# A change to a kernel

A Trainium2 kernel in raw Bass. Each change is traced through the code before it is run; then its result is given, and at the end why.

## The inputs

From the reference program:

~~~python
D_MODEL = 2048
BATCH = 1
SEQ = 256
DEPTH = 1
CHUNK = 64
N_META = 16
HEAD_DIM = 128
SB_HEADS = 8
FOX_HEADS = 8
SB_WIDTH = SB_HEADS * HEAD_DIM
FOX_WIDTH = FOX_HEADS * HEAD_DIM
MIX_WIDTH = SB_WIDTH + FOX_WIDTH
C_IN = 3 * SB_WIDTH + 4 * FOX_WIDTH + FOX_HEADS
Q_BLOCK = 128
PEER_HEADS = 8
PEER_TOPK = 16
N_KEYS = 128
N_EXPERTS = N_KEYS * N_KEYS
D_KEY = 256
PEER_BLOCK = 128
EPS = 1e-6
N_ATTN_HEADS = 8
ATTN_WIDTH = N_ATTN_HEADS * HEAD_DIM
MOBA_BLOCK = 256
MOBA_TOPK = 3
Q_CHUNK = 32
ROPE_THETA = 10000.0
SSM_WIDTH = D_MODEL // 2
SSM_GROUP = 16
SSM_GROUPS = SSM_WIDTH // SSM_GROUP
SSM_STATE = 64
FFN_HIDDEN = 5632
CONV_WIDTH = 3
N_BRANCHES = 2
N_MOD = 6
IN_WIDTH = 3 * ATTN_WIDTH + SSM_WIDTH + N_BRANCHES * D_MODEL
NEG_INF = -1e30
_drawn_inputs = setup_inputs
def setup_inputs(seed=0):
    out = dict(first_inputs(seed))
    for name, value in second_inputs(seed + 1).items():
        if name != "x":
            out[name + "_2"] = value
    return out
def setup_inputs(seed=0):
    import zlib
    import numpy as np
    out = dict(_drawn_inputs(seed))
    spreads = {}
    factors = {'fox_q_gain': 4.75,
     'fox_k_gain': 5.353,
     'sb_out_gain': 2.991,
     'fox_out_gain': 4.491,
     'norm_ffn': 2.714,
     'b_mod_2': 7.94,
     'norm1_g_2': 8.0,
     'q_norm_g_2': 8.0,
     'k_norm_g_2': 8.0,
     'ssm_lambda_re_2': 64.0,
     'ssm_lambda_im_2': 64.0,
     'ssm_log_dt_2': 64.0,
     'ssm_b_re_2': 64.0,
     'ssm_b_im_2': 64.0,
     'ssm_c_re_2': 64.0,
     'ssm_c_im_2': 64.0,
     'w_glu_2': 3.336,
     'b_glu_2': 196.793,
     'norm2_g_2': 8.0,
     'conv_b_2': 33.473}
    for name, (base, spread) in spreads.items():
        noise = np.random.default_rng([zlib.crc32(name.encode()), seed]).standard_normal(out[name].shape)
        drawn = base * np.exp(spread * noise) if base else spread * noise
        out[name] = __import__('jax').numpy.asarray(drawn.astype(out[name].dtype))
    for name, factor in factors.items():
        out[name] = (out[name] * factor).astype(out[name].dtype)
    return out
~~~

## The kernel

This version passes the check below. Parts that the changes do not touch are left out, as marked.

~~~python
from contextlib import ExitStack, contextmanager
import numpy as np
import concourse.bass as bass
from concourse import mybir
F32 = mybir.dt.float32
F32R = mybir.dt.float32r
BF16 = mybir.dt.bfloat16
I32 = mybir.dt.int32
U32 = mybir.dt.uint32
ALU = mybir.AluOpType
ACT = mybir.ActivationFunctionType
AX = mybir.AxisListType
P = 128
SEQ = 256
META = 16
KEYS = META + SEQ
D = 2048
KC = D // P
HEADS = 8
# ... lines 20 to 30 left out
N_MOD = 6
MOD_FIRST = 3
MOD_RING = 4
# ... lines 34 to 45 left out
STREAM = [("w_in", 112), ("w_out", 32), ("w_query", 32), ("peer_u", 256), ("peer_v", 256), ("w_in_2", 128),
          ("w_glu", 8), ("w_attn_br", 16), ("w_ssm_br", 16), ("w_out_2", 32), ("w_up", 176), ("w_down", 88)]
# ... lines 48 to 53 left out
SPLITS = {"h": 4, "merged": 8, "h2": 12, "h3": 16, "ys0": 17, "ya": 18, "ys": 20, "m2": 24, "h4": 28}
# ... lines 55 to 57 left out
    def link(self, ins):
        ins.then_inc(self.sem, 1)
        self.done += 1
        self.eng.wait_ge(self.sem, self.turn + self.done)
# ... lines 62 to 75 left out
def build(nc, d, out):
    ctx = ExitStack()
    with ctx:
# ... lines 79 to 82 left out
        at = -(-nc.sbuf_base // 32) * 32
        arena = sb("arena", [P, 2 * KC * KEYS])
        hhi = nc.alloc_sbuf_tensor_at("hhi", [P, KC, KEYS], F32R, offset=at)
        hlo = nc.alloc_sbuf_tensor_at("hlo", [P, KC, KEYS], F32R, offset=at + KC * KEYS * 4)
        def split_view(name, offset, rows, row, wide):
            lead = offset % 32 // 4
            whole = nc.alloc_sbuf_tensor_at(name, [P, lead + rows * row], F32R, offset=offset - 4 * lead)
            return whole[:, lead:lead + rows * row].rearrange("p (a b) -> p a b", a=rows)[:, :, 0:wide]
# ... lines 91 to 96 stand in the diff
        ya_hi, ya_lo = parts("ya_parts", 8, 192)
        at_hi, at_lo = parts("at_parts", 8, 8 * SEQ * 4 + 192)
        mg_hi, mg_lo = parts("mg_parts", 8, 8 * SEQ * 4 + 192)
# ... lines 100 to 105 stand in the diff
        at_big = -(-nc.sbuf_base // 32) * 32
        big = sb("big", [P, 128 * SEQ])
        ident = sb("ident", [P, P])
        ones = sb("ones", [P, P])
# ... lines 110 to 120 left out
        mod = sb("mod", [P, N_MOD * KC])
# ... lines 122 to 124 left out
        ev_first = [nc.alloc_sbuf_tensor_at("ev_first" + part, [P, SEQ], F32R, offset=at_rstd + k * KEYS * 4)
                    for k, part in enumerate(("_hi", "_lo"))]
# ... lines 127 to 137 left out
        PS = ctx.enter_context(nc.psum_tensor("PS", [P, 8, 512], F32))
# ... lines 139 to 155 left out
        xT = region(X1, KC, KEYS)
        x2 = region(128 * SEQ - KC * SEQ, KC, SEQ)
# ... lines 158 to 169 left out
        neg_wide = [region(18944 + KEYS * k, KEYS) for k in range(2)]
        seen = late[:, 0:416]
        modacc = region(19968, MOD_EARLY, D)
        modring = region(24320, MOD_RING, D)
        modring_mid, modmid = region(16 * KEYS, 2, D), region(12592, D)
        ask_hi = split_view("ask_hi", at_big + 4 * 8496, KC, SEQ, SEQ)
# ... lines 176 to 181 stand in the diff
        TAIL = 88
        qx = region(TAIL * SEQ, 16, SEQ)
        sx = region((TAIL + 16) * SEQ, 2, 16, N_SUB)
        T0 = (TAIL + 32) * SEQ
# ... lines 186 to 207 left out
        s5_cos = [region(B2 + 5120 + 2048 * k, 4, SEQ) for k in range(2)]
        turned = [bst.rearrange("p a b c -> p (a b c)").rearrange("p (a b) -> p a b", a=2), region(B2, 2, SEQ)]
        a2_vn = [region(B2 + 1024 + 2560 * k, 2, SEQ) for k in range(2)]
        a2_p = [region(B2 + 1536 + 2560 * k, 2, 2, SEQ) for k in range(2)]
# ... lines 212 to 217 stand in the diff
        mtmp = region(B2 + 2048, 2, SEQ)
        h2b = region(B2 + 2560, KC, SEQ)
        sqb = region(B2 + 6656, KC, SEQ)
        acc_t = region(0, 2, D)
        act = region(0, FC, SEQ)
        early = split_view("early", at_big + 4 * (24 * SEQ + 20), 2 * KC, 320, 320).rearrange("p (h c) w -> p h c w", h=2)
        cva = region(B2, SEQ)
# ... lines 225 to 229 left out
        quarters_used = sem("quarters_used")
# ... lines 231 to 233 left out
        banks_free = sem("banks_free")
# ... lines 235 to 273 left out
        row_ready, best_ready, best_exp, picks_done = (sem("pk_" + n) for n in "row best exp done".split())
# ... lines 275 to 294 left out
        def _(sp):
# ... lines 296 to 299 left out
            for name, halves in STREAM:
                with sp.Fori(0, halves // RING) as g:
# ... lines 302 to 304 left out
            for q in range(4):
                sp.wait_ge(y_ready, q + 1)
                sp.dma_start(out[:, 4 * q:4 * q + 4, :], x2[:, 4 * q:4 * q + 4, :]).then_inc(y_out, 16)
# ... lines 308 to 425 left out
        def _(pe):
            CUT = 240
            def three(out, hi, lo, rhi, rlo, start, stop, cut=False, **more):
                pe.matmul(out, hi, rhi, start=start, stop=False, **more)
                if cut:
                    pe.matmul(out[:, 0:CUT], hi, rlo[:, 0:CUT], start=False, stop=False, **more)
                    pe.matmul(out[:, CUT:], hi, rlo[:, CUT:], start=False, stop=False, **more)
# ... lines 433 to 438 stand in the diff
                    dense_turn(name, chunk0, width, first, inputs=inputs)
                    first += 1
                with pe.Fori(first, n) as g:
                    dense_turn(name, chunk0, width, g, cuts=cuts)
# ... lines 443 to 447 left out
            def head_sums(of, width, bank):
                for i in range(4):
                    for q in range(4):
                        o = width - of[4 * i + q].shape[-1]
                        last = pe.matmul(PS[32 * q:32 * q + 32, bank, o:width], onecol[:, 31 - i:63 - i], of[4 * i + q],
                                         start=i == 0, stop=i == 3)
                last.then_inc(head_sum, 1)
            def spread_of(n):
                row = 32 * (n % 4) + n // 4
                return ident[:, row:row + 1].to_broadcast([P, P])
            def head_spread(n, bank, of):
                pe.wait_ge(head_rstd, 1)
                pe.matmul(PS[:, bank, 0:of.shape[-1]], spread_of(n), of,
                          start=True, stop=True).then_inc(head_wide, 1)
            def dense_turn(name, chunk0, width, g, after=None, inputs=None, halves=None, shift=0, tiles=None, cuts=()):
                h0_ = FIRST[name]
                if True:
                    for c in range(4):
                        pe.wait_ge(banks_free, g * 4 + (chunk0 + c + 1))
                        for half in range(2):
                            for kc in range(8):
                                if kc % 4 == 0:
                                    pe.wait_ge(lo_ready, g * 16 + 2 * (RING + h0_ + 2 * c + half) + kc // 4 + 1)
                                    if inputs is not None and c == 0:
                                        pe.wait_ge(in_ready, inputs + 2 * half + kc // 4 + 1)
# ... lines 473 to 478 stand in the diff
                                if kc % 4 == 3:
                                    last.then_inc(quarters_used, 1)
                        if after is not None:
                            after(c)
            def dense_step(name, chunk0, c, inputs=None, width=SEQ, cut=False):
                h0_ = FIRST[name]
                hi, lo = (t[:, :, KEYS - width:] for t in (hhi, hlo)) if name == "w_in" else (in_hi_, in_lo_)
                pe.wait_ge(banks_free, 4 + chunk0 + c - 1)
                for half in range(2):
                    for kc in range(8):
# ... lines 489 to 492 left out
                        at_ = slice(kc * P, (kc + 1) * P)
                        last = three(PS[:, c % 2, 0:width], whi[:, half, at_], wlo[:, half, at_],
                                     hi[:, half * 8 + kc, :], lo[:, half * 8 + kc, :],
                                     half == 0 and kc == 0, half == 1 and kc == 7, cut and half == 0 and kc == 3)
                        if kc % 4 == 3:
                            last.then_inc(quarters_used, 1)
            def dense_half(name, chunk0, hi, lo, cuts=()):
                h0_ = FIRST[name]
                with pe.Fori(0, dict(STREAM)[name] // 8) as g:
                    for c in range(8):
                        pe.wait_ge(banks_free, g * 8 + (chunk0 + c + 1))
                        for kc in range(8):
                            if kc % 4 == 0:
                                pe.wait_ge(lo_ready, g * 16 + 2 * (RING + h0_ + c) + kc // 4 + 1)
                            at_ = slice(kc * P, (kc + 1) * P)
                            last = three(PS[:, (c + 2) % 4, 0:SEQ], whi[:, c % 2, at_], wlo[:, c % 2, at_],
                                         hi[:, kc, :], lo[:, kc, :], kc == 0, kc == 7, c in cuts and kc == 3)
                            if kc % 4 == 3:
                                last.then_inc(quarters_used, 1)
            def spread(name, turns, staged):
                h0_ = FIRST[name]
                def body(g, opening, cut):
                    for b in range(4):
                        pe.wait_ge(stage_lo, g * 4 + (staged + b + 1))
                        for half in range(2):
                            if opening and b == 0 and half == 1:
                                pe.wait_ge(banks_free, 4 + 336 + 2 * FC)
                            for m in range(8):
# ... lines 521 to 523 left out
                                at_ = slice(m * P, (m + 1) * P)
                                last = three(PS[:, (mm // 2 + 4) % 8, (mm % 2) * SEQ:(mm % 2 + 1) * SEQ], whi[:, half, at_],
                                             wlo[:, half, at_], dn_hi[:, b % 2, :], dn_lo[:, b % 2, :],
                                             opening and b == 0 and mm % 2 == 0, False, cut and b == 1 and mm == 5,
                                             skip_group_check=True)
                                if m % 4 == 3:
                                    last.then_inc(quarters_used, 1)
# ... lines 531 to 535 left out
            def spread_tokens(name, turns, staged, cuts):
                h0_ = FIRST[name]
                def body(g, opening, cut=False):
                    for b in range(4):
                        opens = opening and b == 0
                        e_hi, e_lo = ev_first if opens else (ev_hi[:, b % 2, :], ev_lo[:, b % 2, :])
                        pe.wait_ge(stage_lo, g * 4 + (staged + b + 1))
                        for half in range(2):
                            if opens:
                                pe.wait_ge(banks_free, 4 + 88 + N_SUB - 2 + 2 * half)
                            for q in range(2):
                                pe.wait_ge(lo_ready, g * 16 + 2 * (RING + h0_ + 2 * b + half) + q + 1)
                                for t in range(2):
                                    o_ = slice(t * P, (t + 1) * P)
                                    for side in range(2):
                                        bank = PS[:, t * 4 + half * 2 + q, side * SEQ:(side + 1) * SEQ]
                                        at_ = slice((2 * q + side) * SEQ, (2 * q + side + 1) * SEQ)
                                        pe.matmul(bank, e_hi[:, o_], whi[:, half, at_], start=opens and side == 0,
                                                  stop=False, skip_group_check=True)
                                        if cut and b == 1 and half == 0 and q == 1 and t == 0 and side == 0:
                                            for part in (slice(0, CUT), slice(CUT, SEQ)):
                                                pe.matmul(bank[:, part], e_hi[:, o_],
                                                          wlo[:, half, (2 * q + side) * SEQ + part.start:(2 * q + side) * SEQ + part.stop],
                                                          start=False, stop=False, skip_group_check=True)
                                        else:
                                            pe.matmul(bank, e_hi[:, o_], wlo[:, half, at_], start=False, stop=False,
                                                      skip_group_check=True)
                                        last = pe.matmul(bank, e_lo[:, o_], whi[:, half, at_], start=False,
                                                         stop=False, skip_group_check=True)
                                last.then_inc(quarters_used, 1)
                body(0, True)
                for at, until in zip((0,) + cuts, cuts + (turns,)):
# ... lines 568 to 571 left out
            def mod_sum_rows(acc, count, bank):
                for i in range(count // 4):
                    for q in range(4):
                        n = count // 4 * q + i
                        last = pe.matmul(PS[32 * q:32 * q + 32, bank, 0:P], onecol[:, 31 - i:63 - i], acc[:, n * P:(n + 1) * P],
                                         start=i == 0, stop=i == count // 4 - 1)
                last.then_inc(mod_rowed, 1)
            def mod_turn(turn, bank):
                pe.wait_ge(mod_kept, turn)
                pe.transpose(PS[:, bank, P:2 * P], mod_rows, ident[:, :]).then_inc(mod_summed, 1)
            def keep_warm(n, bank):
                for _ in range(n):
                    pe.matmul(PS[:, bank, 0:P], ones[:, :], ones[:, :], start=True, stop=True)
# ... lines 585 to 607 left out
            def fox_weights_turned(h):
# ... lines 609 to 611 left out
                for k, at_ in enumerate((META, second + META, second + META + P)):
                    pe.transpose(PS[:, 2, k * P:(k + 1) * P], fox_P[:, at_:at_ + P], ident[:, :])
                for t, at_ in enumerate((0, second)):
                    last = pe.transpose(PS[0:META, 3, t * P:(t + 1) * P], fox_P[:, at_:at_ + META], ident[:, :])
# ... lines 616 to 628 left out
            def sb_scores(h):
                pe.wait_ge(banks_free, 4 + 24 + 3 * h + 2)
                pe.wait_ge(sb_logw, h)
                for j, (a, b, q) in enumerate(Z):
                    last = pe.matmul(PS[:, 5, a:b], sb_k[:, h % 2, j * P:(j + 1) * P], sb_q[:, h % 2, q:SEQ], start=True, stop=True)
                last.then_inc(sb_z, 1)
            def sb_later(h):
                pe.wait_ge(sb_log, h + 1)
                for j, (a, b, q) in enumerate(Z):
# ... lines 638 to 648 left out
            def sb_values(h):
# ... lines 650 to 652 left out
                for j, (a, b, q) in enumerate(Z):
# ... lines 654 to 709 left out
                dense_step("w_in", 0, c, 0 if c == 0 else None, SEQ if narrow(c) else KEYS)
                beside_in(c)
            pe.wait_ge(modw_used, MOD_EARLY * KC + MOD_RING)
            keep_warm(10, 6)
# ... lines 714 to 728 stand in the diff
                    mod_sum_rows(modacc.rearrange("p a b -> p (a b)"), MOD_EARLY * KC, 6)
                if n == 3:
                    mod_turn(1, 6)
            def squares_after(c):
                if c == 0:
                    sum_squares(sq0[:, :, META:], squares_mid, added_mid)
            asked = ((ask_hi[:, 0:8, :], ask_lo[:, 0:8, :]), (ask_hi[:, 8:, :], ask_lo[:, 8:, :]))
            dense_turn("w_query", 72, SEQ, 0, squares_after, None, asked, tiles=ask_low, cuts=(1,))
# ... lines 737 to 752 left out
            dense_turn("peer_u", 88, SEQ, 0, mod_after, SPLITS["merged"], cuts=(1,))
            dense("peer_u", 88, SEQ, (1, 17), cuts=(1,))
            mod_turn(2, 7)
            dense("peer_u", 88, SEQ, (17, 18), cuts=(1,))
# ... lines 757 to 786 left out
            def read_out(n):
# ... lines 788 to 790 left out
                for k, (part, of) in enumerate(((0, ta), (2, tb), (1, q_), (1, p))):
# ... lines 792 to 861 left out
            pe.wait_ge(in_ready, SPLITS["ys0"])
            dense_half("w_glu", 280, ysh, ysl, cuts=(1,))
            pe.wait_ge(in_ready, SPLITS["ya"])
            dense_half("w_attn_br", 288, at_hi, at_lo, cuts=(1,))
            pe.wait_ge(in_ready, SPLITS["ys"])
# ... lines 867 to 873 stand in the diff
                    half = kc // 8
                    if kc % 4 == 0:
                        pe.wait_ge(lo_ready, 2 * (RING + FIRST["w_up"] + 8 * g + 2 * c + half) + kc // 4 % 2 + 1)
                    if g == 0 and c == 0 and (kc == 0 or kc >= 12):
                        pe.wait_ge(early_lo, max(kc + 2, 13))
                    at_ = slice(kc % 8 * P, (kc % 8 + 1) * P)
                    last = three(PS[:, c, 0:SEQ + 2], whi[:, half, at_], wlo[:, half, at_], early[:, 0, kc, 0:SEQ + 2],
                                 early[:, 1, kc, 0:SEQ + 2], kc == 0, kc == KC - 1)
                    if kc % 4 == 3:
                        last.then_inc(quarters_used, 1)
# ... lines 884 to 888 left out
            dense_turn("w_up", 336, SEQ, EARLY // 4, inputs=SPLITS["m2"], cuts=(1,))
# ... lines 890 to 892 left out
        def _(sc):
            s = Steps(sc, act_steps)
            f = sc.activation
            def split(g, first, n):
                for k in range(2):
                    m = first + n + k
                    sc.wait_ge(raw_in[m % RING], g * 32 + 16 * (m // RING + 1))
                    for q in range(2):
                        sc.wait_ge(quarters_used, g * 16 + (2 * m + q + 1))
                        f(whi[:, m % PAIRS, quarter(q)], raw[:, m % RING, quarter(q)], ACT.Copy).then_inc(hi_ready, 1)
            def copy_out(name, chunk0, tiles, at, dst, func, width):
                with sc.Fori(0, tiles // 4) as g:
                    for k in range(4):
                        split(g, FIRST[name] + 2 * at, 2 * k + 2)
                        sc.wait_ge(quarters_used, g * 16 + 2 * (PAIRS + FIRST[name] + 2 * (at + k + 1)))
                        f(dst(g * 4 + (at + k)), PS[:, k, 0:width], func).then_inc(banks_free, 1)
            def copy_squares(name, dst, squares_to, width, turns=(0, 4)):
                with sc.Fori(*turns) as g:
                    for k in range(4):
                        split(g, FIRST[name], 2 * k + 2)
                        sc.wait_ge(quarters_used, g * 16 + 2 * (PAIRS + FIRST[name] + 2 * (k + 1)))
# ... lines 914 to 922 left out
            def split_input(n, src, base, group, o, shift=None):
                for k in range(src.shape[1] // group):
                    sc.wait_ge(in_f32, n + k + 1)
                    if shift is not None:
                        for c in range(base + k * group, base + (k + 1) * group):
                            i = f(in_hi_[:, c, :], src[:, c - base, :], ACT.Identity, bias=shift(c))
                        i.then_inc(in_hi, 1)
                        continue
                    f((hhi if o == 0 else at_hi)[:, base + k * group:base + (k + 1) * group, :], src[:, k * group:(k + 1) * group, :],
                      ACT.Copy).then_inc(in_hi, 1)
            def spread_in(name, turns, of, staged, last, lead=0, of_lead=None, beside=None):
                def body(g, end, of, to=None):
                    for k in range(4):
                        if not (end and k == 3):
                            sc.wait_ge(quarters_used, g * 16 + 2 * (PAIRS + FIRST[name] + 2 * k))
                            if name == "peer_v":
                                sc.wait_ge(gated, g * 4 + (k + 2))
                            f((ev_hi if name == "peer_v" else dn_hi)[:, (k + 1) % 2, :], to if to is not None and k == 3 else of(g * 4 + (k + 1)),
# ... lines 941 to 943 left out
                if lead:
                    with sc.Fori(0, lead - 1) as g:
                        body(g, False, of_lead)
                    body(lead - 1, False, of_lead, of(4 * lead))
                    sc.wait_ge(stage_lo, 4 * lead)
                    sc.dma_start(x2[:, :, :], d["x1"]).then_inc(x1_back, 16)
                if beside is not None:
                    for g in range(lead, 9):
                        body(g, False, of)
                        beside(g)
                    lead = 9
                with sc.Fori(lead, turns - 1) as g:
# ... lines 956 to 963 left out
            for m in range(2):
                sc.wait_ge(raw_in[m], 16)
                sc.wait_ge(quarters_used, 2 * m + 2)
                f(whi[:, m, :], raw[:, m, :], ACT.Copy).then_inc(hi_ready, 2)
# ... lines 968 to 971 left out
            def split_quarter(m, q):
                if q == 0:
                    sc.wait_ge(raw_in[m % RING], 16 * (m // RING + 1))
                sc.wait_ge(quarters_used, 2 * m + q + 1)
                f(whi[:, m % PAIRS, quarter(q)], raw[:, m % RING, quarter(q)], ACT.Copy).then_inc(hi_ready, 1)
# ... lines 977 to 979 left out
            def beside_in(c):
# ... lines 981 to 996 left out
                if c == 34:
                    sc.wait_ge(modw_used, MOD_EARLY * KC + MOD_RING)
                    sc.dma_start(xT[:, :, :], d["x"]).then_inc(x0_again, 16)
# ... lines 1000 to 1043 left out
                if c == 53:
                    sc.wait_ge(in_f32, SPLITS["h"] + 1)
                    f(fox_hi[:, 0:4, :], fox_y[:, 0:4, :], ACT.Copy).then_inc(in_hi, 1)
                    sc.wait_ge(mvar, 2)
                    f(rstd[:, 1, 0:SEQ], rstd[:, 1, 0:SEQ], ACT.Sqrt).then_inc(mrstd, 1)
            for c in range(56):
# ... lines 1050 to 1052 left out
                else:
                    split_half(112)
                    sc.wait_ge(in_f32, SPLITS["h"] + 3)
                    f(fox_hi[:, 4:7, :], fox_y[:, 4:7, :], ACT.Copy).then_inc(in_hi, 1)
                    sc.wait_ge(quarters_used, 2 * (PAIRS + 2 * 55 + 1))
                    f(sb_hi, sb_y, ACT.Copy).then_inc(in_hi, 1)
                sc.wait_ge(quarters_used, 2 * (PAIRS + 2 * (c + 1)))
# ... lines 1060 to 1077 left out
            f(fox_hi[:, 7, :], fox_y[:, 7, :], ACT.Copy).then_inc(in_hi, 1)
            split_half(113)
            for c in range(KC):
                split(0, FIRST["w_out"], 2 * c + 2)
                sc.wait_ge(banks_free, 4 + 56 + c + 1)
                f(ask_hi[:, c, :], xT[:, c, META:], ACT.Copy, scale=vecs[:, V_FFN + c:V_FFN + c + 1]).then_inc(ask_high, 1)
                f(sq0[:, c, META:], xT[:, c, META:], ACT.Square).then_inc(squares_mid, 1)
            sc.dma_start(d["x1"], xT[:, :, META:]).then_inc(x1_saved, 16)
            def high_tiles(k):
                sc.wait_ge(in_f32, SPLITS["merged"] + k + 1)
                f(tok_hi[:, 4 * k:4 * k + 4, :], hm[:, 4 * k:4 * k + 4, :], ACT.Copy).then_inc(in_hi, 1)
# ... lines 1089 to 1101 left out
            def gelus(g, start, k):
                split(g, FIRST["peer_u"] + 2 * start, 2 * k + 2)
                sc.wait_ge(quarters_used, g * 16 + 2 * (PAIRS + FIRST["peer_u"] + 2 * (start + k + 1)))
# ... lines 1105 to 1145 left out
            for q in range(4):
                sc.wait_ge(quarters_used, 2 * (PAIRS + FIRST["w_in_2"]) - 3 + q)
                f(acc_t[:, 0, q * 512:(q + 1) * 512], PS[:, q, :], ACT.Copy).then_inc(acc_copied_a, 1)
            for q in range(4):
                sc.wait_ge(x2_ready, q + 1)
                f(sqb[:, 4 * q:4 * q + 4, :], x2[:, 4 * q:4 * q + 4, :], ACT.Square).then_inc(squares_pv, 1)
# ... lines 1152 to 1209 left out
            for c in range(64):
# ... lines 1211 to 1216 left out
                sc.wait_ge(quarters_used, 2 * (PAIRS + FIRST["w_in_2"] + 2 * (c + 1)))
# ... lines 1218 to 1230 left out
            for k in range(8):
                if k % 2 == 0:
                    split(0, FIRST["w_glu"], k + 2)
                sc.wait_ge(quarters_used, 2 * (PAIRS + FIRST["w_glu"] + k + 1))
# ... lines 1235 to 1238 left out
            for k in range(16):
# ... lines 1240 to 1244 left out
                if k in (4, 5):
                    part = slice(4 * (k - 4), 4 * (k - 4) + 4)
                    sc.wait_ge(in_f32, SPLITS["ya"] + k - 3)
                    f(ya_hi[:, part, :], p2[:, 24 + 4 * (k - 4):28 + 4 * (k - 4), :], ACT.Copy).then_inc(in_hi, 1)
# ... lines 1249 to 1258 left out
            f(early[:, 0, :, SEQ:SEQ + 2], mod[:, 48:64].unsqueeze(2).to_broadcast([P, KC, 2]), ACT.Copy).then_inc(early_hi, 1)
            for c in range(KC):
                split(0, FIRST["w_out_2"], 2 * c + 2)
                sc.wait_ge(banks_free, 4 + 320 + c + 1)
                f(early[:, 0, c, 0:SEQ], x2[:, c, :], ACT.Copy, scale=gmod[:, c:c + 1]).then_inc(early_hi, 1)
                f(sqb[:, c, :], x2[:, c, :], ACT.Square).then_inc(squares_end, 1)
# ... lines 1265 to 1279 left out
            for c in range(EARLY + 4):
# ... lines 1281 to 1289 left out
                for t in tiles_at(c):
                    sc.wait_ge(plain_tile, t + 1)
                    f(up_hi[:, t, :], h2b[:, t, :], ACT.Identity, bias=mod[:, 48 + t:49 + t]).then_inc(high_tile, 1)
# ... lines 1293 to 1295 left out
            sc.wait_ge(quarters_used, 2 * (PAIRS + FIRST["w_up"] + 2 * (EARLY + 4)))
            pre(EARLY + 3)
            silu(EARLY + 3)
            def up_turn(g, end=False):
                for k in range(4):
                    if end and k == 3:
                        sc.wait_ge(quarters_used, 2 * (PAIRS + FIRST["w_down"] - 2) + 1)
                        f(dn_hi[:, 0, :], act[:, 0, :], ACT.Copy).then_inc(stage_hi, 1)
                    split(g, FIRST["w_up"], 2 * k + 2)
                    sc.wait_ge(quarters_used, g * 16 + 2 * (PAIRS + FIRST["w_up"] + 2 * (k + 1)))
# ... lines 1306 to 1317 left out
        def _(dv):
# ... lines 1319 to 1324 left out
            def split(g, first, n):
                for k in range(2):
                    m = first + n + k
                    for q in range(2):
                        dv.wait_ge(hi_ready, g * 16 + (2 * m + q + 1))
                        dv.tensor_tensor(wlo[:, m % PAIRS, quarter(q)], raw[:, m % RING, quarter(q)],
                                         whi[:, m % PAIRS, quarter(q)], ALU.subtract).then_inc(lo_ready, 1)
# ... lines 1332 to 1400 left out
            def head_scale(n, bank, of, gain):
                dv.wait_ge(head_wide, n + 1)
                dv.scalar_tensor_tensor(of, of, gain, PS[:, bank, 0:of.shape[-1]], ALU.mult, ALU.mult).then_inc(qk_ready, 1)
# ... lines 1404 to 1413 left out
            dv.memset(gmod[:, 15:16], 0.0).then_inc(quarters_used, 2 * PAIRS)
            dv.memset(small[:, 27:28], 0.0).then_inc(banks_free, 4)
            dv.memset(small[:, 28:29], 0.0).then_inc(modw_used, MOD_RING)
            for n, one in enumerate((s5_gel, ma_free, ma_free, rot_done, act_ready)):
# ... lines 1418 to 1428 left out
            def keep_mod_rows(turn, bank):
                dv.wait_ge(mod_rowed, turn)
                dv.tensor_copy(mod_rows, PS[:, bank, 0:P]).then_inc(mod_kept, 1)
            def add_mod(first, count, bank):
                by_four = lambda v: v.rearrange("p (q r) -> p q r", q=4)
                return dv.tensor_tensor(by_four(mod[:, first:first + count]), by_four(PS[:, bank, P:2 * P])[:, :, 0:count // 4],
                                        by_four(vecs[:, V_BMOD + first:V_BMOD + first + count]), ALU.add)
            dv.wait_ge(c_ready, 1)
            def accumulate(part, kc, acc, row):
                dv.wait_ge(modw_in[kc % MOD_RING], part * (KC // MOD_RING * 16) + (kc // MOD_RING + 1) * 16)
                dv.wait_ge(modw_used, part * KC + (kc + MOD_RING))
                if kc == 0:
                    i = dv.tensor_scalar(acc, row, small[:, 8:9], None, ALU.mult)
                else:
                    i = dv.scalar_tensor_tensor(acc, row, small[:, 8 + kc:9 + kc], acc, ALU.mult, ALU.add)
                i.then_inc(modw_used, 1)
            def split_quarter(m, q):
                dv.wait_ge(hi_ready, 2 * m + q + 1)
                dv.tensor_tensor(wlo[:, m % PAIRS, quarter(q)], raw[:, m % RING, quarter(q)],
                                 whi[:, m % PAIRS, quarter(q)], ALU.subtract).then_inc(lo_ready, 1)
# ... lines 1449 to 1484 left out
            def beside_in(c):
# ... lines 1486 to 1488 left out
                if c == 3:
                    dv.wait_ge(flog, 1)
                    for q in range(4):
                        rows = slice(32 * q, 32 * q + HEADS)
                        dv.tensor_copy(rstd[rows, 1, 0:KEYS], PS[rows, 5, 0:KEYS]).then_inc(flog_kept, 1)
# ... lines 1494 to 1546 left out
                if c in (54, 55):
                    if c == 54:
                        dv.wait_ge(in_hi, SPLITS["h"] + 1)
                        dv.tensor_tensor(fox_lo[:, 0:4, :], fox_y[:, 0:4, :], fox_hi[:, 0:4, :], ALU.subtract).then_inc(in_ready, 1)
# ... lines 1551 to 1563 left out
            dv.tensor_tensor(fox_lo[:, 4:7, :], fox_y[:, 4:7, :], fox_hi[:, 4:7, :], ALU.subtract)
            dv.wait_ge(in_hi, SPLITS["h"] + 3)
            dv.tensor_tensor(sb_lo, sb_y, sb_hi, ALU.subtract)
# ... lines 1567 to 1569 left out
            dv.tensor_tensor(fox_lo[:, 7, :], fox_y[:, 7, :], fox_hi[:, 7, :], ALU.subtract).then_inc(in_ready, 3)
            split_half(113)
            dv.wait_ge(x0_again, 16)
            def ask_low_tile(c):
                dv.wait_ge(ask_high, c + 1)
                dv.scalar_tensor_tensor(ask_lo[:, c, :], xT[:, c, META:], vec(V_FFN + c), ask_hi[:, c, :],
                                        ALU.mult, ALU.subtract).then_inc(ask_low, 1)
            for c in range(KC):
                if c == 2:
                    keep_mod_rows(1, 6)
                split_half(FIRST["w_out"] + 2 * c + 2)
                if c > 0:
# ... lines 1582 to 1588 stand in the diff
            dv.wait_ge(banks_free, 4 + 72)
            ask_low_tile(KC - 1)
            def low_tiles(k):
                dv.wait_ge(in_hi, SPLITS["merged"] + k + 1)
                tiles = slice(4 * k, 4 * k + 4)
                dv.tensor_tensor(tok_lo[:, tiles, :], hm[:, tiles, :], tok_hi[:, tiles, :], ALU.subtract).then_inc(in_ready, 1)
            def plain_tiles(k):
                for c in range(4 * k, 4 * k + 4):
                    i = dv.scalar_tensor_tensor(hm[:, c, :], xT[:, c, META:], vec(V_FFN + c), rstd[:, 0, 0:SEQ], ALU.mult, ALU.mult)
                i.then_inc(in_f32, 1)
            for c in range(KC):
# ... lines 1600 to 1616 left out
                for n in (() if c == 0 else (0, 1) if c == 1 else (c,)):
                    dv.wait_ge(quarters_used, 2 * (PAIRS + FIRST["w_query"] + 2 * (n + 1)))
                    dv.tensor_tensor(qx[:, n, :], PS[:, n % 4, 0:SEQ], rstd[:, 0, 0:SEQ], ALU.mult).then_inc(banks_free, 1)
            v1, v2, vb = (small_t[:, k, :] for k in range(3))
            def low(u, n):
                m, q = FIRST["peer_u"] + 2 + n // 2, n % 2
                dv.wait_ge(hi_ready, u * 16 + (2 * m + q + 1))
                dv.tensor_tensor(wlo[:, m % PAIRS, quarter(q)], raw[:, m % RING, quarter(q)],
                                 whi[:, m % PAIRS, quarter(q)], ALU.subtract).then_inc(lo_ready, 1)
# ... lines 1626 to 1698 left out
            link(dv.scalar_tensor_tensor(gmod[:, :], mod[:, 16:32], 1.0, vecs[:, V_N1:V_N1 + KC], ALU.add, ALU.mult))
# ... lines 1700 to 1703 left out
            def beside_values(g, k):
# ... lines 1705 to 1735 left out
                if 14 <= g < 30 and k < 3:
                    part, kc = divmod(3 * (g - 14) + k, KC)
                    acc, row = modlate[:, part, :], modring_late[:, kc % MOD_RING, :]
# ... lines 1739 to 1741 left out
                    if kc == 0:
                        i = dv.tensor_scalar(acc, row, small[:, 8:9], None, ALU.mult)
                    else:
                        i = dv.scalar_tensor_tensor(acc, row, small[:, 8 + kc:9 + kc], acc, ALU.mult, ALU.add)
                    i.then_inc(modw_used, 1)
            spread_in("peer_v", N_SUB // 4, lambda j: ga[:, j - 16, :], 0, False, 4, lambda j: ga[:, j + 112, :], beside_values)
            for q in range(4):
                dv.wait_ge(quarters_used, 2 * (PAIRS + FIRST["w_in_2"]) - 3 + q)
                move(acc_t[:, 1, q * 512:(q + 1) * 512], PS[:, 4 + q, :]).then_inc(acc_copied_v, 1)
            dv.wait_ge(x1_back, 16)
            for q in range(4):
                dv.wait_ge(acc_turned, q + 1)
                for a in range(2):
                    part = x2[:, 4 * q + 2 * a:4 * q + 2 * a + 2, :]
# ... lines 1756 to 1759 left out
            normalise(3, SEQ, x2, h2b, SPLITS["h2"], lambda c: gmod[:, c:c + 1], lambda c: mod[:, c:c + 1], 1)
# ... lines 1761 to 1913 left out
            for k in range(16):
# ... lines 1915 to 1920 left out
                if k in (6, 7):
                    part = slice(4 * (k - 6), 4 * (k - 6) + 4)
                    dv.wait_ge(in_hi, SPLITS["ya"] + k - 5)
                    dv.tensor_tensor(ya_lo[:, part, :], p2[:, 24 + 4 * (k - 6):28 + 4 * (k - 6), :], ya_hi[:, part, :],
                                     ALU.subtract).then_inc(in_ready, 1)
                dv.wait_ge(quarters_used, 2 * (PAIRS + FIRST["w_attn_br"] + k + 1))
# ... lines 1927 to 1929 left out
            def merged_low(q):
                hi, lo = (t[:, 4 * q:4 * q + 4, :] if q < 2 else m[:, 4 * q - 8:4 * q - 4, :]
                          for t, m in ((mg_hi, mhi), (mg_lo, mlo)))
                dv.wait_ge(in_hi, SPLITS["ys"] + q + 1)
                dv.tensor_tensor(lo, h2b[:, 4 * q:4 * q + 4, :], hi, ALU.subtract).then_inc(in_ready, 1)
            for k in range(16):
# ... lines 1936 to 1938 left out
                dv.wait_ge(quarters_used, 2 * (PAIRS + FIRST["w_ssm_br"] + k + 1))
# ... lines 1940 to 1952 left out
            link(dv.scalar_tensor_tensor(gmod[:, :], mod[:, 64:80], 1.0, vecs[:, V_N2:V_N2 + KC], ALU.add, ALU.mult))
            dv.wait_ge(early_hi, 1)
            dv.tensor_tensor(early[:, 1, :, SEQ:SEQ + 2], mod[:, 48:64].unsqueeze(2).to_broadcast([P, KC, 2]),
                             early[:, 0, :, SEQ:SEQ + 2], ALU.subtract).then_inc(early_lo, 1)
            def early_low(c):
                dv.wait_ge(early_hi, c + 2)
                dv.scalar_tensor_tensor(early[:, 1, c, 0:SEQ], x2[:, c, :], gmod[:, c:c + 1], early[:, 0, c, 0:SEQ],
                                        ALU.mult, ALU.subtract).then_inc(early_lo, 1)
            for c in range(KC):
                split_half(FIRST["w_out_2"] + 2 * c + 2)
                if c > 0:
# ... lines 1964 to 1970 stand in the diff
            def scaled(n):
                dv.wait_ge(quarters_used, 2 * (PAIRS + FIRST["w_up"] + 2 * (n + 1)))
                dv.tensor_copy(up_base[:, n:n + 1], PS[:, n % 4, SEQ:SEQ + 1])
                dv.tensor_tensor(PS[:, n % 4, 0:SEQ], PS[:, n % 4, 0:SEQ], rstd[:, 0, 0:SEQ], ALU.mult).then_inc(up_scaled, 1)
# ... lines 1975 to 1984 left out
            def plain(t):
                dv.scalar_tensor_tensor(h2b[:, t, :], x2[:, t, :], gmod[:, t:t + 1], rstd[:, 0, 0:SEQ],
                                        ALU.mult, ALU.mult).then_inc(plain_tile, 1)
            def low_part(t):
                dv.wait_ge(high_tile, t + 1)
                i = dv.scalar_tensor_tensor(up_lo[:, t, :], h2b[:, t, :], mod[:, 48 + t:49 + t], up_hi[:, t, :],
# ... lines 1991 to 2017 left out
            def up_turn(g, end=False):
                for k in range(4):
                    if end and k == 3:
                        dv.wait_ge(stage_hi, N_SUB + 1)
                        dv.tensor_tensor(dn_lo[:, 0, :], act[:, 0, :], dn_hi[:, 0, :], ALU.subtract).then_inc(stage_lo, 1)
# ... lines 2023 to 2037 left out
            for q in range(4):
                dv.wait_ge(quarters_used, 2 * (PAIRS + TOTAL) - 3 + q)
                for c in range(4 * q, 4 * q + 4):
                    i = dv.scalar_tensor_tensor(x2[:, c, :], PS[:, (c // 2 + 4) % 8, (c % 2) * SEQ:(c % 2 + 1) * SEQ],
                                                mod[:, 80 + c:81 + c], x2[:, c, :], ALU.mult, ALU.add)
                i.then_inc(y_ready, 1)
INPUTS = ("x", "vecs", "convw", "w_f", "keys", "pos", "lam", "s5_b", "s5_c", "w_mod") + tuple(n for n, _ in STREAM)
def kernel(x, meta_tokens, norm_mix, w_in, b_forget, fox_q_gain, fox_k_gain, sb_out_gain, fox_out_gain, w_out,
           norm_ffn, peer_w_query, peer_sub_keys, peer_u, peer_v, c_2, positions_2, w_mod_2, b_mod_2, norm1_g_2,
           w_in_2, q_norm_g_2, k_norm_g_2, ssm_lambda_re_2, ssm_lambda_im_2, ssm_log_dt_2, ssm_b_re_2, ssm_b_im_2,
           ssm_c_re_2, ssm_c_im_2, ssm_d_2, w_glu_2, b_glu_2, w_attn_br_2, w_ssm_br_2, w_out_2, norm2_g_2, w_up_2,
# ... lines 2049 to 2059 left out
    rows = np.concatenate([np.asarray(meta_tokens), np.asarray(x)[0]], axis=0)
    a["x"] = rows.reshape(KEYS, KC, P).transpose(2, 1, 0)
    half = P // 2
# ... lines 2063 to 2088 left out
    a["w_out_2"] = chunks(np.asarray(w_out_2)[0])
# ... lines 2090 to 2098 left out
    for part, (b, c) in enumerate(((ssm_b_re_2, ssm_c_re_2), (ssm_b_im_2, ssm_c_im_2))):
# ... lines 2100 to 2119 left out
~~~

## The check

Each version is built for the chip and then run in the instruction-level simulator with its race detector on. The run must end, and the outputs must be finite and agree with the reference within bounds. A version can fail by a data race, a semaphore race, a deadlock, NaN or inf, wrong values, a read of memory that it has not written, or a refusal by the build. The simulator fills memory that was never written with NaN and refuses most reads of bytes that still belong to an earlier tile. The race detector takes semaphore waits and drains, with what follows from them, as order. Queue order serves between TensorE's matmuls and transposes, except in the row-tile case below; on another engine it does not order a compute instruction's write after an earlier compute instruction's read, whatever the distance. It also counts as data races, when nothing orders them, two engines on one PSUM bank and 32-partition quadrant, reads included; two matmuls from different row tiles of one tiling mode into one bank and quadrant; and two Pool instructions in which different Q7 cores both read or both write the same 16 partitions, the cores being counted from each operand's start partition. A wait on an engine's compute instruction covers its earlier compute instructions. Most reads of SBUF or PSUM bytes last written under another tensor's name are refused, padding included.

## Change 1, to the kernel above

~~~diff
--- before.py
+++ after.py
@@ -91,6 +91,10 @@
         def parts(name, rows, beyond, row=SEQ):
             return [split_view(name + part, at + k * KC * KEYS * 4 + beyond, rows, row, SEQ)
                     for k, part in enumerate(("_hi", "_lo"))]
+        def both_parts(name, offset, gap, rows, row=SEQ):
+            lead = offset % 32 // 4
+            whole = nc.alloc_sbuf_tensor_at(name, [P, lead + 2 * gap], F32R, offset=offset - 4 * lead)
+            return whole[:, lead:].rearrange("p (h x) -> p h x", h=2)[:, :, 0:rows * row].rearrange("p h (a b) -> p a h b", a=rows)
         sb_hi, sb_lo = parts("sb_parts", 8, 192)
         tok_hi, tok_lo = parts("tok_parts", KC, 192)
         in_hi_, in_lo_ = parts("in_parts", KC, 192)
@@ -100,6 +104,8 @@
         up_hi, up_lo = parts("up_parts", KC, 192)
         dn_hi, dn_lo = parts("dn_parts", 2, 192)
         ev_hi, ev_lo = parts("ev_parts", 2, 64)
+        in_both = both_parts("in_both", at + 192, KC * KEYS, KC)
+        half_both = both_parts("half_both", at + 8 * SEQ * 4 + 192, KC * KEYS, 8)
         raw = sb("raw", [P, RING, HALF])
         whi = sb("whi", [P, PAIRS, HALF], F32R)
         wlo = sb("wlo", [P, PAIRS, HALF], F32R)
@@ -176,6 +182,7 @@
         ask_lo = split_view("ask_lo", at_big + 4 * 14640, KC, SEQ, SEQ)
         fox_hi = split_view("fox_hi", at_big + 4 * 24304, 8, SEQ, SEQ)
         fox_lo = split_view("fox_lo", at_big + 4 * 26352, 8, SEQ, SEQ)
+        fox_both = both_parts("fox_both", at_big + 4 * 24304, 8 * SEQ, 8)
         hm = region(0, KC, SEQ)
         up_base = small_t[:, 0:2, :].rearrange("p a b -> p (a b)")
         ga = region(0, N_SUB, SEQ)
@@ -212,6 +219,7 @@
         a2_pt = [region(B2 + 2560 + 2560 * k, 2, 2, SEQ) for k in range(2)]
         ysh = split_view("ysh", at_big + 4 * (B2 + 6192), 8, SEQ, SEQ)
         ysl = split_view("ysl", at_big + 4 * (B2 + 8240), 8, SEQ, SEQ)
+        m_both = both_parts("m_both", at_big + 4 * (8 * SEQ - 16), 8 * SEQ, 8)
         glug = region(B2, 8, SEQ)
         mhi = split_view("mhi", at_big + 4 * (8 * SEQ - 16), 8, SEQ, SEQ)
         mlo = split_view("mlo", at_big + 4 * (16 * SEQ - 16), 8, SEQ, SEQ)
@@ -433,6 +441,10 @@
                 else:
                     pe.matmul(out, hi, rlo, start=False, stop=False, **more)
                 return pe.matmul(out, lo, rhi, start=False, stop=stop, **more)
+            def merged(bank, hi, lo, both, start, stop):
+                halves = bank.rearrange("p (a b) -> p a b", a=2)
+                pe.matmul(halves, hi, both, start=start, stop=False)
+                return pe.matmul(halves[:, 1, :], lo, both[:, 0, :], start=False, stop=stop)
             def dense(name, chunk0, width, turns=None, inputs=None, cuts=()):
                 first, n = turns or (0, dict(STREAM)[name] // 8)
                 if inputs is not None:
@@ -473,6 +485,12 @@
                                 if tiles is not None and c == 0 and (half + kc == 0 or half * 8 + kc >= 12):
                                     pe.wait_ge(tiles, max(half * 8 + kc + 1, 12))
                                 at_ = slice(kc * P, (kc + 1) * P)
+                                if name == "w_out_2":
+                                    last = merged(PS[:, (c + shift) % 4, :], whi[:, half, at_], wlo[:, half, at_], halves[half][:, kc],
+                                                  half == 0 and kc == 0, half == 1 and kc == 7)
+                                    if kc % 4 == 3:
+                                        last.then_inc(quarters_used, 1)
+                                    continue
                                 hi, lo = tuple(t[:, half * 8:, :] for t in ((tok_hi, tok_lo) if name == "peer_u" else (up_hi, up_lo))) if halves is None else halves[half]
                                 last = three(PS[:, (c + shift) % 4, 0:width], whi[:, half, at_], wlo[:, half, at_], hi[:, kc, :], lo[:, kc, :],
                                              half == 0 and kc == 0, half == 1 and kc == 7, c in cuts and half == 0 and kc == 3)
@@ -714,15 +732,15 @@
             for n in range(KC):
                 pe.wait_ge(banks_free, 56 + n + 1)
                 for half in range(2):
-                    hi, lo = (fox_hi, fox_lo) if half == 0 else (sb_hi, sb_lo)
+                    both = fox_both if half == 0 else in_both
                     for kc in range(8):
                         if kc % 4 == 0:
                             pe.wait_ge(lo_ready, 2 * (RING + FIRST["w_out"] + 2 * n + half) + kc // 4 + 1)
                             if n == 0:
                                 pe.wait_ge(in_ready, SPLITS["h"] + 2 * half + kc // 4 + 1)
                         at_ = slice(kc * P, (kc + 1) * P)
-                        last = three(PS[:, (n + 2) % 4, 0:SEQ], whi[:, half, at_], wlo[:, half, at_], hi[:, kc, :], lo[:, kc, :],
-                                     half == 0 and kc == 0, half == 1 and kc == 7, n in (1, 4) and half == 0 and kc == 3)
+                        last = merged(PS[:, (n + 2) % 4, :], whi[:, half, at_], wlo[:, half, at_], both[:, kc],
+                                      half == 0 and kc == 0, half == 1 and kc == 7)
                         if kc % 4 == 3:
                             last.then_inc(quarters_used, 1)
                 if n == 0:
@@ -867,7 +885,7 @@
             dense_half("w_ssm_br", 304, ya_hi, ya_lo, cuts=(1,))
             for g in range(4):
                 dense_turn("w_out_2", 320, SEQ, g, None, SPLITS["ys"] if g == 0 else None,
-                           ((mg_hi, mg_lo), (mhi, mlo)), shift=2, cuts=(1,) if g == 0 else ())
+                           (half_both, m_both), shift=2)
             def early_chunk(g, c):
                 pe.wait_ge(banks_free, 336 + 4 * g + c + (3 if g == 0 and c < 2 else 1))
                 for kc in range(KC):
@@ -1582,7 +1600,8 @@
                     ask_low_tile(c - 1)
                 split_half(FIRST["w_out"] + 2 * c + 3)
                 dv.wait_ge(quarters_used, 2 * (PAIRS + FIRST["w_out"] + 2 * (c + 1)))
-                dv.tensor_tensor(xT[:, c, META:], xT[:, c, META:], PS[:, (c + 2) % 4, 0:SEQ], ALU.add).then_inc(banks_free, 1)
+                link(dv.tensor_tensor(xT[:, c, META:], xT[:, c, META:], PS[:, (c + 2) % 4, 0:SEQ], ALU.add))
+                dv.tensor_tensor(xT[:, c, META:], xT[:, c, META:], PS[:, (c + 2) % 4, SEQ:], ALU.add).then_inc(banks_free, 1)
                 if c in MID_ADDED:
                     kc = MID_ADDED.index(c)
                     accumulate(MOD_EARLY, kc, modmid[:, :], modring_mid[:, kc % 2, :])
@@ -1964,7 +1983,9 @@
                     early_low(c - 1)
                 split_half(FIRST["w_out_2"] + 2 * c + 3)
                 dv.wait_ge(quarters_used, 2 * (PAIRS + FIRST["w_out_2"] + 2 * (c + 1)))
-                dv.scalar_tensor_tensor(x2[:, c, :], PS[:, (c + 2) % 4, 0:SEQ], mod[:, 32 + c:33 + c], x2[:, c, :],
+                link(dv.scalar_tensor_tensor(x2[:, c, :], PS[:, (c + 2) % 4, 0:SEQ], mod[:, 32 + c:33 + c], x2[:, c, :],
+                                             ALU.mult, ALU.add))
+                dv.scalar_tensor_tensor(x2[:, c, :], PS[:, (c + 2) % 4, SEQ:], mod[:, 32 + c:33 + c], x2[:, c, :],
                                         ALU.mult, ALU.add).then_inc(banks_free, 1)
             dv.wait_ge(banks_free, 4 + 336)
             early_low(KC - 1)
~~~

### Trace

**Step 1, the hunks in order.**
- `both_parts` allocates one F32R tensor at a fixed address and views it as `[P, rows, 2, row]`.
- `in_both` and `half_both` cover the arena bytes of the `parts` pairs. `fox_both` and `m_both` cover bytes inside `big`.
- `merged` issues one 512-column matmul (`hi` against both halves) and one 256-column matmul (`lo` against the high half) into one PSUM bank.
- In `dense_turn`, `w_out_2` takes `merged` and then `continue`.
- The `w_out` loop reads `fox_both` and `in_both` instead of `fox_hi/lo` and `sb_hi/lo`.
- The `w_out_2` call passes `(half_both, m_both)`.
- VectorE adds two PSUM halves into `xT` (w_out) and into `x2` (w_out_2), with `link` between them. `banks_free` still rises by 1, on the second.

**Step 2, are the new views well formed and at the right bytes?** `at` is a multiple of 32, so `at + 192` has `lead = 0`. `in_both` has gap `KC * KEYS` = 16 × 272 = 4352 floats = 17408 bytes, equal to the `k * KC * KEYS * 4` between `_hi` and `_lo` in `parts`. So `in_both[:, kc]` is rows kc of `sb_hi` and `sb_lo`, shape `[P, 2, 256]`.

`half_both` starts at `at + 8192 + 192`, as `mg_parts` does, with the same gap. `fox_both` starts at float 24304 with gap 2048, and 24304 + 2048 = 26352, the start of `fox_lo`. `m_both` starts at 8 × 256 − 16 = 2032 with gap 2048, reaching 4080, the start of `mlo`. All byte offsets are multiples of 32. The addresses agree.

**Step 3, do the new tensors run past the arena?** The arena is 34816 bytes. `in_both` spans 34816 bytes from `at + 192`, so its declared extent ends 192 bytes past the arena. `half_both` ends 8384 bytes past it, in the area where `raw` follows. The slice `[:, :, 0:rows * row]` cuts the access: the last float `half_both` reads is at 8384 + 17408 + 8192 = 33984 bytes, inside the arena. No access goes beyond. Whether the fixed-address call objects to a declared overlap is not printed; the code already overlays many such tensors on `arena` and `big`.

**Step 4, the matmul operands.** `PS[:, (n + 2) % 4, :]` is 512 fp32 = 2048 bytes, one bank. `halves` is `[P, 2, 256]`; the moving operand has 128 partitions and 2 × 256 = 512 elements. The Trainium skill's PSUM page limits one matmul output to one bank of 512 fp32, and this sits exactly at the limit. Partitions come from dim 0 and the later dims step along the row, as required.

**Step 5, is the arithmetic right?** At kc = 0 of half 0 `start` clears the bank's bits and writes 512 columns: left `hi·hi`, right `hi·lo`. The second matmul adds `lo·hi` to the right. A middle trip, half 1 kc = 3, accumulates in both. At half 1 kc = 7 the last one carries `stop=True` on the right half only. The left half never gets `stop`; per the skill's PSUM page, `last_mm` has no effect on hardware. Whether the builder minds an unclosed left group is not shown. Left plus right equals the old three-term sum.

**Step 6, VectorE's sum and the bank handshake.** For w_out, c = 0: `dv.wait_ge(quarters_used, ...)` holds the left add until the bank is complete. `link` increments its semaphore and waits for it, so the second add reads the updated `xT[:, 0, META:]`. Only the second increments `banks_free`, so PE's `pe.wait_ge(banks_free, 56 + n + 1)` and ScalarE's wait before `ask_hi` see both adds done. The count per tile stays 1. The w_out_2 pair has the same form, and each add takes just one tensor input from PSUM. No data race and no stall comes from here.

**Step 7, are the `quarters_used` counts kept?** The new branch increments at kc = 3 and kc = 7 before `continue`, two per half, as before. The `lo_ready`, `banks_free` and `in_ready` waits stand ahead of the branch. The w_out loop keeps its waits too. Counts close.

**Step 8, who writes the bytes of `fox_both`, and under what name?** The last writers before its first read are `f(fox_hi[:, 0:4, :], fox_y[:, 0:4, :], ACT.Copy)`, `f(fox_hi[:, 4:7, :], ...)`, `f(fox_hi[:, 7, :], ...)` on ScalarE and `dv.tensor_tensor(fox_lo[:, 0:4, :], ...)`, `fox_lo[:, 4:7, :]`, `fox_lo[:, 7, :]` on VectorE. `fox_hi` and `fox_lo` come from `split_view("fox_hi", ...)` and `split_view("fox_lo", ...)`, each with its own `alloc_sbuf_tensor_at(name, ...)`. `fox_both` comes from another `alloc_sbuf_tensor_at("fox_both", ...)`. No printed line writes through `fox_both`, and the diff moves no writer to it.

The check states that most reads of SBUF or PSUM bytes last written under another tensor's name are refused. The passing code's printed pairs obey that: `sb_hi` written and read as `sb_hi`, `ask_hi` as `ask_hi`, `early` as `early`, even where they share an address with a sibling view. The first trip, n = 0, half = 0, kc = 0, waits for `in_ready` at `SPLITS["h"] + 1`, then reads `fox_both[:, 0]`. Those bytes were last written as `fox_hi` and `fox_lo`. The read is refused there, on every schedule.

**Step 9, the other three views.** `in_both` at half = 1 reads bytes written by `f(sb_hi, sb_y, ACT.Copy)` and `dv.tensor_tensor(sb_lo, sb_y, sb_hi, ...)`, named `sb_parts_hi` and `sb_parts_lo`. `half_both` and `m_both` read what `merged_low` writes through `mg_lo` and `mlo`; their high-part writers are left out, but the diff alters none of them. All three meet the same rule later.

**Step 10, weighing.** Addresses, shapes, semaphore counts, bank use and the sum all hold. The open `stop` on the left half and the declared overlap rest on behaviour that is not shown. What remains certain is the foreign-name read: the first `w_out` matmul reads `fox_both`, whose bytes were last written as `fox_hi` and `fox_lo`. The forecast is that the simulator refuses that read.

Verdict before the run: it reads memory that it has not written, or goes out of bounds (chance of passing: 10 in 100).

### Result

The version read memory that it had not written, or went out of bounds.

~~~text
RuntimeError: Attempt to read data for sbuf tensor fox_both_77 (id: 55) accessed memory that's potentially conflicting with
  - fox_hi_75 (line 89, 
~~~

## Why change 1 failed

Another version passed the same check. Against the failing version:

~~~diff
--- before.py
+++ after.py
@@ -88,24 +88,22 @@
             lead = offset % 32 // 4
             whole = nc.alloc_sbuf_tensor_at(name, [P, lead + rows * row], F32R, offset=offset - 4 * lead)
             return whole[:, lead:lead + rows * row].rearrange("p (a b) -> p a b", a=rows)[:, :, 0:wide]
-        def parts(name, rows, beyond, row=SEQ):
-            return [split_view(name + part, at + k * KC * KEYS * 4 + beyond, rows, row, SEQ)
-                    for k, part in enumerate(("_hi", "_lo"))]
         def both_parts(name, offset, gap, rows, row=SEQ):
             lead = offset % 32 // 4
             whole = nc.alloc_sbuf_tensor_at(name, [P, lead + 2 * gap], F32R, offset=offset - 4 * lead)
             return whole[:, lead:].rearrange("p (h x) -> p h x", h=2)[:, :, 0:rows * row].rearrange("p h (a b) -> p a h b", a=rows)
-        sb_hi, sb_lo = parts("sb_parts", 8, 192)
-        tok_hi, tok_lo = parts("tok_parts", KC, 192)
-        in_hi_, in_lo_ = parts("in_parts", KC, 192)
-        ya_hi, ya_lo = parts("ya_parts", 8, 192)
-        at_hi, at_lo = parts("at_parts", 8, 8 * SEQ * 4 + 192)
-        mg_hi, mg_lo = parts("mg_parts", 8, 8 * SEQ * 4 + 192)
-        up_hi, up_lo = parts("up_parts", KC, 192)
-        dn_hi, dn_lo = parts("dn_parts", 2, 192)
-        ev_hi, ev_lo = parts("ev_parts", 2, 64)
-        in_both = both_parts("in_both", at + 192, KC * KEYS, KC)
-        half_both = both_parts("half_both", at + 8 * SEQ * 4 + 192, KC * KEYS, 8)
+        def parts(name, rows, beyond):
+            both = both_parts(name, at + beyond, KC * KEYS, rows)
+            return both[:, :, 0, :], both[:, :, 1, :], both
+        sb_hi, sb_lo, sb_both = parts("sb_parts", 8, 192)
+        tok_hi, tok_lo, tok_both = parts("tok_parts", KC, 192)
+        in_hi_, in_lo_, in_both = parts("in_parts", KC, 192)
+        ya_hi, ya_lo, ya_both = parts("ya_parts", 8, 192)
+        at_hi, at_lo, at_both = parts("at_parts", 8, 8 * SEQ * 4 + 192)
+        mg_hi, mg_lo, mg_both = parts("mg_parts", 8, 8 * SEQ * 4 + 192)
+        up_hi, up_lo, up_both = parts("up_parts", KC, 192)
+        dn_hi, dn_lo, dn_both = parts("dn_parts", 2, 192)
+        ev_hi, ev_lo, ev_both = parts("ev_parts", 2, 64)
         raw = sb("raw", [P, RING, HALF])
         whi = sb("whi", [P, PAIRS, HALF], F32R)
         wlo = sb("wlo", [P, PAIRS, HALF], F32R)
@@ -180,9 +178,8 @@
         modring_mid, modmid = region(16 * KEYS, 2, D), region(12592, D)
         ask_hi = split_view("ask_hi", at_big + 4 * 8496, KC, SEQ, SEQ)
         ask_lo = split_view("ask_lo", at_big + 4 * 14640, KC, SEQ, SEQ)
-        fox_hi = split_view("fox_hi", at_big + 4 * 24304, 8, SEQ, SEQ)
-        fox_lo = split_view("fox_lo", at_big + 4 * 26352, 8, SEQ, SEQ)
         fox_both = both_parts("fox_both", at_big + 4 * 24304, 8 * SEQ, 8)
+        fox_hi, fox_lo = fox_both[:, :, 0, :], fox_both[:, :, 1, :]
         hm = region(0, KC, SEQ)
         up_base = small_t[:, 0:2, :].rearrange("p a b -> p (a b)")
         ga = region(0, N_SUB, SEQ)
@@ -219,10 +216,9 @@
         a2_pt = [region(B2 + 2560 + 2560 * k, 2, 2, SEQ) for k in range(2)]
         ysh = split_view("ysh", at_big + 4 * (B2 + 6192), 8, SEQ, SEQ)
         ysl = split_view("ysl", at_big + 4 * (B2 + 8240), 8, SEQ, SEQ)
+        glug = region(B2, 8, SEQ)
         m_both = both_parts("m_both", at_big + 4 * (8 * SEQ - 16), 8 * SEQ, 8)
-        glug = region(B2, 8, SEQ)
-        mhi = split_view("mhi", at_big + 4 * (8 * SEQ - 16), 8, SEQ, SEQ)
-        mlo = split_view("mlo", at_big + 4 * (16 * SEQ - 16), 8, SEQ, SEQ)
+        mhi, mlo = m_both[:, :, 0, :], m_both[:, :, 1, :]
         mtmp = region(B2 + 2048, 2, SEQ)
         h2b = region(B2 + 2560, KC, SEQ)
         sqb = region(B2 + 6656, KC, SEQ)
@@ -732,7 +728,7 @@
             for n in range(KC):
                 pe.wait_ge(banks_free, 56 + n + 1)
                 for half in range(2):
-                    both = fox_both if half == 0 else in_both
+                    both = fox_both if half == 0 else sb_both
                     for kc in range(8):
                         if kc % 4 == 0:
                             pe.wait_ge(lo_ready, 2 * (RING + FIRST["w_out"] + 2 * n + half) + kc // 4 + 1)
@@ -885,7 +881,7 @@
             dense_half("w_ssm_br", 304, ya_hi, ya_lo, cuts=(1,))
             for g in range(4):
                 dense_turn("w_out_2", 320, SEQ, g, None, SPLITS["ys"] if g == 0 else None,
-                           (half_both, m_both), shift=2)
+                           (mg_both, m_both), shift=2)
             def early_chunk(g, c):
                 pe.wait_ge(banks_free, 336 + 4 * g + c + (3 if g == 0 and c < 2 else 1))
                 for kc in range(KC):
~~~

The deciding rule is the stated check: most reads of SBUF or PSUM bytes last written under another tensor's name are refused. The message shows it applied: `fox_both_77` read, in conflict with `fox_hi_75`. The text is cut after that first name.

`fox_both` is its own `alloc_sbuf_tensor_at`, laid over the bytes of `fox_hi` and `fox_lo`: 24304 + 8 * 256 = 26352. ScalarE writes those bytes through `fox_hi` (`fox_hi[:, 0:4, :]`, `[:, 4:7, :]`, `[:, 7, :]`) and VectorE through `fox_lo`; nothing writes through `fox_both`. At n = 0, half = 0, kc = 0 the first `merged` of `w_out` passes its `in_ready` wait and reads `both[:, kc]` under the foreign name. Before the change the matmuls read `fox_hi` and `fox_lo` under the names their writers used.

The repair allocates `fox_both` once and defines `fox_hi, fox_lo = fox_both[:, :, 0, :], fox_both[:, :, 1, :]`. It does the same in `parts` and for `m_both`, and the readers take `sb_both` and `mg_both`. Offsets and gaps stay the same, so this satisfies the checker's naming rule rather than moving data. The refusals that `in_both`, `half_both` and `m_both` would have met were not run.

By the code a chip would read the right bytes, since addresses match and the writes precede `in_ready`; only the checker objects. No chip run is shown.

The trace in hindsight. The forecast was right. Step 8 decided it: separate allocations, last writers only through `fox_hi` and `fox_lo`, and the first read at n = 0. The recounted figures hold: 16 × 272 × 4 = 17408, 2 × 17408 = 34816, 8384 + 17408 + 8192 = 33984, 2032 + 2048 = 4080.

Steps 3 and 5 left two doubts open: declared extents past `arena`, and the left half that never gets `stop`. The passing version keeps both (`parts` now declares `lead + 2 * gap` from `at + beyond`; `merged` is unchanged), so the builder and simulator accept them. Step 9's writers of `mg_hi` and `mhi` rest partly on left-out lines, and its later refusals were not run.

To carry over. When a change adds a second fixed-address tensor over existing bytes so that one instruction can read two buffers together, check that the writers use that same tensor or slices of it; equal addresses and correct waits do not satisfy this checker.
